# A change to a kernel

A Trainium2 kernel in raw Bass. Each change is traced through the code before it is run; then its result is given, and at the end why.

## The inputs

From the reference program:

~~~python
D_MODEL = 1024
BATCH = 1
SEQ = 1024
DEPTH = 2
DEC_BATCH = 8
DEC_SEQ = 1
PAST_LEN = 2048
PAGE_SIZE = 128
N_META = 16
QBLK = 128
N_BUCKETS = 32
MAX_DIST = 128
EPS = 1e-6
A_HEADS = 8
A_KV = 2
A_GROUP = A_HEADS // A_KV
A_DH = 64
A_DV = 2 * A_DH
A_WIDTH = A_HEADS * A_DV
B_HEADS = 4
B_DK = 128
B_DV = 128
B_WIDTH = B_HEADS * B_DV
B_QKV = 2 * B_HEADS * B_DK + B_WIDTH
CONV_W = 4
GDN_CHUNK = 64
C_HEADS = 8
C_KV = 2
C_GROUP = C_HEADS // C_KV
C_DH = 128
C_WIDTH = C_HEADS * C_DH
IDX_HEADS = 8
IDX_DIM = 64
TOPK_MAX = 256
N_BIAS_HEADS = A_HEADS
N_EVEN = (DEPTH + 1) // 2
N_ODD = DEPTH // 2
EVEN_COLS = (A_HEADS * 2 * A_DH, A_KV * 2 * A_DH, A_KV * A_DV, A_WIDTH, B_QKV, B_WIDTH, B_HEADS, B_HEADS)
ODD_COLS = (C_HEADS * C_DH, C_KV * C_DH, C_KV * C_DH, C_WIDTH, IDX_HEADS * IDX_DIM, IDX_DIM, IDX_HEADS)
kernel_name = 'hybrid_diffattn_gdn_dsa_step'
~~~

The reference program's inputs, by name, type and shape:

~~~text
x_prompt: float32 [1, 1024, 1024]
x_sample: float32 [8, 1, 1024]
cache_a_k: float32 [1, 160, 128, 2, 2, 64]
cache_a_v: float32 [1, 160, 128, 2, 128]
state_b_s: float32 [1, 8, 4, 128, 128]
state_b_conv: float32 [1, 8, 3, 1536]
cache_c_k: float32 [1, 160, 128, 2, 128]
cache_c_v: float32 [1, 160, 128, 2, 128]
cache_c_idx: float32 [1, 160, 128, 64]
page_table: int32 [8, 16]
meta: float32 [16, 1024]
bias_table: float32 [32, 8]
final_norm: float32 [1024]
norm_e: float32 [1, 1024]
w_in_e: float32 [1, 1024, 4616]
w_out_e: float32 [1, 1536, 1024]
lam_q1: float32 [1, 64]
lam_k1: float32 [1, 64]
lam_q2: float32 [1, 64]
lam_k2: float32 [1, 64]
subln_a: float32 [1, 128]
conv_b: float32 [1, 4, 1536]
a_log_b: float32 [1, 4]
dt_bias_b: float32 [1, 4]
norm_b: float32 [1, 128]
norm_o: float32 [1, 1024]
w_in_o: float32 [1, 1024, 3144]
w_out_o: float32 [1, 1024, 1024]
~~~

## The kernel

This version passes the check below. Parts that the changes do not touch are left out, as marked.

~~~python
from contextlib import ExitStack
import numpy as np
import concourse.bass as bass
import concourse.mybir as mybir
F32 = mybir.dt.float32
I32 = mybir.dt.int32
BF16 = mybir.dt.bfloat16
ALU = mybir.AluOpType
ACT = mybir.ActivationFunctionType
AX = mybir.AxisListType.X
P = 128
D = 1024
KC = D // P
N_META, SEQ, NB = 16, 1024, 8
L = N_META + SEQ
T = L + NB
FULL = L // P
TAIL = L - FULL * P
LAST = T - FULL * P
NT = FULL + 1
EPS = 1e-6
PAGE, N_PAGES = 128, 16
PAST = PAGE * N_PAGES
H, KV, G = 8, 2, 4
LAM_INIT = 0.8 - 0.6
B_H = 4
CONV = 4
TOPK = 256
NEG = -1e30
SAMPLE_ROW = 32
SLICES = [(0, 350), (350, 350), (700, 348)]
FAR = FULL * P + P - 1
# ... lines 33 to 47 left out
class Steps:
    def __init__(self, eng, sem, base=0):
        self.eng, self.sem, self.base, self.n = eng, sem, base, 0
    def after(self, ins):
        self.n += 1
        ins.then_inc(self.sem, 1)
        self.eng.wait_ge(self.sem, self.base + self.n)
# ... lines 55 to 58 left out
def front(nc, m, io, w, tok, next_load):
# ... lines 60 to 68 left out
    with ExitStack() as own:
        E = own.enter_context
        sb = lambda name, shape: E(nc.sbuf_tensor("fr_" + name, shape, F32))
# ... lines 72 to 77 left out
        s = {x: m.sem("fr_" + x) for x in names.split()}
# ... lines 79 to 314 left out
    rows = E(nc.sbuf_tensor(f"{tag}_rows", [P, 2, KC, P], F32)) if rows is None else rows
# ... lines 316 to 318 left out
        m.sem(f"{tag}_{x}") for x in ("rows", "product", "act_out", "dve_out"))
# ... lines 320 to 419 left out
        for part in parts:
# ... lines 421 to 469 left out
def feature_units(nc, m, w, first, dest, tag, w_in):
    tiles = dest.shape[1]
# ... lines 472 to 495 left out
def gate_programs(own, nc, m, io):
# ... lines 497 to 505 left out
    def load(sp):
# ... lines 507 to 510 left out
        sp.dma_start(m.gates[0:TAIL, FULL, :], m.tok[FULL * P:L, c0:c0 + 8]).then_inc(raw_in, 16)
# ... lines 512 to 525 left out
        steps = Steps(dve, step)
# ... lines 527 to 531 left out
        steps.after(nc.vector.scalar_tensor_tensor(out=x[:], in0=x[:], scalar=0.0, in1=e[:], op0=ALU.max,
                                                   op1=ALU.add))
        steps.after(nc.vector.scalar_tensor_tensor(out=m.gates[:, :, 0:4], in0=x[:], scalar=-1.0,
                                                   in1=head(rate[:]), op0=ALU.mult, op1=ALU.mult))
# ... lines 536 to 538 left out
def convolve_and_normalise(nc, m, io, w_in):
# ... lines 540 to 542 left out
    with ExitStack() as own:
# ... lines 544 to 548 left out
        ys = E(nc.sbuf_tensor("cv_ys", [P, 2, NF, NB], F32))
# ... lines 550 to 562 left out
        with nc.Block() as block:
# ... lines 564 to 621 left out
            def _(act):
# ... lines 623 to 628 left out
                nc.scalar.activation(m.mixT[:, :, L:T], ys[:, 0], ACT.Silu).then_inc(silued, 1)
                out = 0
                for f in range(NF):
                    act.wait_ge(conv_out, f + 1)
                    nc.scalar.activation(m.mixT[:, f, 0:L], y[:, f % 2], ACT.Silu).then_inc(silued, 1)
# ... lines 634 to 651 left out
            def _(dve):
# ... lines 653 to 658 left out
                for r in range(3):
                    steps.after(nc.vector.tensor_tensor(ys[:, 1], old[:, :, :, r], w(r), ALU.mult))
                    ins = nc.vector.tensor_tensor(ys[:, 0], ys[:, 0], ys[:, 1], ALU.add)
                    if r < 2:
                        steps.after(ins)
                ins.then_inc(sample_out, 1)
                dve.sem_inc(silued, 1)
                n0 = steps.n
                with dve.Fori(0, NF // 2) as i:
                    steps = Steps(dve, conv_step, 6 * i + n0)
                    for s in range(2):
# ... lines 670 to 674 left out
                        for k in range(1, CONV):
                            ins = nc.vector.scalar_tensor_tensor(out=y[:, s:s + 1, k:L], in0=x(0, L - k),
# ... lines 677 to 680 left out
                        ins.then_inc(conv_out, 1)
                dve.wait_ge(rooted, NS)
                nc.vector.reciprocal(root[:], root[:]).then_inc(inverse, 1)
                for j in range(NQK * NS):
                    n, (t0, tn) = j // NS, SLICES[j % NS]
                    dve.wait_ge(widened, j + 1)
                    part = m.mixT[:, n, t0:t0 + tn]
                    nc.vector.tensor_tensor(part, part, m.ps[:, WIDE[j % 2], 0:tn], ALU.mult).then_inc(scaled, 1)
                gates_dve(dve)
def delta_prompt(nc, m, io):
    HG = B_H // 2
    CHUNKS = [(c, c * P, P if c < FULL else TAIL) for c in range(NT)]
    with ExitStack() as own:
        E = own.enter_context
        sb = lambda name, shape: E(nc.sbuf_tensor("dp_" + name, shape, F32))
# ... lines 696 to 707 left out
        SUM, REST, TOTAL = 0, 1, 2
# ... lines 709 to 719 left out
        z = {x: m.sem("dp_" + x) for x in names.split()}
# ... lines 721 to 746 left out
        with nc.Block() as block:
# ... lines 748 to 808 left out
            def _(act):
# ... lines 810 to 815 left out
                def rows_of(c, C):
                    for g in both:
                        act.wait_ge(s[g]["turn_mm"], c + 1)
                        for h in range(HG):
# ... lines 820 to 823 left out
                            at = 4 + HG * g + h
# ... lines 825 to 1155 left out
class DeltaSamples:
    NS = NB * B_H
    SPREAD, OUT, SUMS, KS, GATE = (7, 6), 6, 7, 6, 7
    GATE_AT = 192
    def __init__(self, nc, m, io, E, wide, turned):
        sb = lambda name, shape: E(nc.sbuf_tensor("ds_" + name, shape, F32))
# ... lines 1162 to 1171 left out
        self.s = {x: m.sem("ds_" + x) for x in names.split()}
    def load(self, sp):
# ... lines 1174 to 1176 left out
        sp.dma_start(self.gate, m.tok[L:T, TOK_R:TOK_R + 512]).then_inc(s["in_"], 16)
# ... lines 1178 to 1191 left out
    def gates(self, pe):
        pe.wait_ge(self.s["rs_out"], 1)
        for h in range(B_H):
            at = self.GATE_AT + h * NB
# ... lines 1196 to 1223 left out
        V, m, s = self.nc.vector, self.m, self.s
        self.steps = steps = Steps(dve, s["own_step"])
# ... lines 1226 to 1233 left out
        V, s = self.nc.vector, self.s
# ... lines 1235 to 1242 left out
        V, m, s = self.nc.vector, self.m, self.s
# ... lines 1244 to 1257 left out
    def finish(self, dve):
        V, m, s, steps = self.nc.vector, self.m, self.s, self.steps
# ... lines 1260 to 1266 left out
        out = m.actT[:, H:H + B_H, L:T].rearrange("p h b -> p b h")
# ... lines 1268 to 1274 left out
def store_kv(sp, m, outs):
    for prompt, samples, rows in outs:
        sp.dma_start(prompt[0:FULL * P].rearrange("(t p) c -> p t c", p=P), rows[:, 0:FULL, :]).then_inc(m.s_out, 16)
        sp.dma_start(prompt[FULL * P:L], rows[0:TAIL, FULL, :]).then_inc(m.s_out, 16)
# ... lines 1279 to 1316 left out
def prompt_attention(nc, m, tok, diff, out_gain, outs):
    NC = 2 if diff else 1
    TURN = 2 if diff else 1
    tag = "aa" if diff else "ac"
    NEAR = 2 * P
    LATE = 6 if diff else 5
    with ExitStack() as own:
        E = own.enter_context
        sb = lambda name, shape: E(nc.sbuf_tensor(f"{tag}_{name}", shape, F32))
        bias = sb("bias", [P, H, NEAR])
        prob = sb("prob", [P, 2, NC, L])
        mix = sb("mix", [P, 2, L]) if diff else None
# ... lines 1329 to 1337 left out
        tiles = [] if diff else selected(m)
        if not diff:
            wmax = max(x.shape[-1] for x, _ in tiles)
            hits = E(nc.sbuf_tensor("ac_hits", [P, 2, wmax], BF16))
            equal, rank = sb("equal", [P, wmax]), sb("rank", [P, wmax])
            neg, count, left = sb("neg", [P, 1]), sb("count", [P, len(tiles)]), sb("left", [P, len(tiles)])
# ... lines 1344 to 1346 left out
        s = {x: m.sem(f"{tag}_{x}") for x in names.split()}
# ... lines 1348 to 1355 left out
        for n, (p, _) in enumerate(heads):
            for k, (w0, w1) in enumerate(chunks[n]):
# ... lines 1358 to 1367 left out
        def region(n, c, k, w0, w1):
            p = heads[n][0]
            bank = 2 * ((chunks_before[n] + k) % 2) + c if diff else p.regions[n % 2]
            at = bank * 512 - chunks[n][k][0]
            return m.ps[:].rearrange("p b c -> p (b c)")[0:p.R, at + w0:at + w1]
# ... lines 1373 to 1383 left out
        def marks_at(stage, first, count):
            at = {mark_head(j, first + k): (j, k) for j in range(len(tiles)) for k in range(count)}
            return lambda n: stage(*at[n]) if n in at else None
        with nc.Block() as block:
# ... lines 1388 to 1428 left out
            def _(pe):
# ... lines 1430 to 1435 left out
                def scores(n):
# ... lines 1437 to 1446 left out
                    for k, (w0, w1) in enumerate(chunks[n]):
# ... lines 1448 to 1450 left out
                        for c in range(NC):
                            half = slice(64 * c, 64 * c + 64)
# ... lines 1453 to 1497 left out
            def _(act):
                def exps(n):
                    p, h = heads[n]
                    for c in range(NC):
                        act.wait_ge(s["lowest"], NC * n + c + 1)
                        dst = prob[0:p.R, n % 2, c, 0:p.W]
                        nc.scalar.activation(dst, dst, ACT.Exp, scale=-1.0, bias=mx[0:p.R, n % 2, 2, c:c + 1],
                                             accum_out=den[0:p.R, n % 4, c:c + 1]).then_inc(s["exp_half"], 1)
                def copy_turned(n):
                    p, h = heads[n]
                    for k, (b0, bn) in enumerate(p.groups):
# ... lines 1509 to 1532 left out
                def restore(j, k=0):
                    x, rows = tiles[j]
                    nc.scalar.activation(x[0:rows], x[0:rows], ACT.Copy, scale=m.sign[0:rows, j:j + 1])\
                        .then_inc(s["restored"], 1)
                def write(j, k):
                    x, rows = tiles[j]
                    act.wait_ge(s["marked"], j + 1)
                    nc.scalar.activation(x[0:rows], hits[0:rows, j % 2, 0:x.shape[-1]], ACT.Identity, scale=-NEG,
# ... lines 1541 to 1547 left out
                pipeline(0, N, [(marks_at(lambda j, k: restore(j + 2) if j + 2 < len(tiles) else None, 6, 1), 0),
# ... lines 1549 to 1551 left out
            def _(dve):
# ... lines 1553 to 1556 left out
                def maxima(n):
                    p, h = heads[n]
                    near = max(0, p.q0 - P)
                    at = near - p.q0 + P
                    low = lambda j, c: mx[0:p.R, n % 2, j, c:c + 1]
                    out = lambda c, w0, w1: prob[0:p.R, n % 2, c, w0:w1]
                    bias_p = bias[0:p.R, h, at:at + p.W - near]
# ... lines 1564 to 1567 left out
                    if not diff and p.t >= 2:
# ... lines 1569 to 1571 left out
                        part = region(n, 0, 0, near, p.W)
                        nc.vector.tensor_tensor(part, part, bias_p, ALU.add).then_inc(s["near_out"], 1)
                        dve.wait_ge(s["near_out"], n - 2 * H + 1)
                        nc.vector.tensor_tensor_reduce(out=out(0, 0, p.W), in0=region(n, 0, 0, 0, p.W),
                                                       in1=m.chosen[p.t][0:p.R, 0:p.W], scale=-1.0, scalar=LOW,
                                                       op0=ALU.add, op1=ALU.min, accum_out=low(2, 0))\
                            .then_inc(s["lowest"], 1)
                        return
                    for k, (w0, w1) in enumerate(chunks[n]):
                        dve.wait_ge(s["scores_mm"], chunks_before[n] + k + 1)
                        far = min(w1, near)
                        for c in range(NC):
                            if far > w0:
                                if k:
                                    dve.wait_ge(s["far_out"], far_out[n, 0, c])
                                nc.vector.tensor_scalar(out(c, w0, far), region(n, c, k, w0, far), -1.0,
                                                        low(0, c) if k else LOW, ALU.mult, ALU.min,
                                                        accum_out=low(k, c)).then_inc(s["far_out"], 1)
                        if w1 < p.W:
                            continue
                        for c in range(NC):
# ... lines 1593 to 1595 left out
                            nc.vector.tensor_tensor_reduce(out=out(c, near, p.W), in0=region(n, c, k, near, p.W),
# ... lines 1597 to 1599 left out
                                                           accum_out=low(2, c)).then_inc(s["lowest"], 1)
# ... lines 1601 to 1617 left out
                def gated(p):
                    R, w = p.R, (slice(0, p.R), p.t % 2)
# ... lines 1620 to 1634 left out
                def mark(j, k):
                    x, rows = tiles[j]
                    w, done = x.shape[-1], MARK_OPS * j
                    G_, Q, K = hits[0:rows, j % 2, 0:w], equal[0:rows, 0:w], rank[0:rows, 0:w]
# ... lines 1639 to 1644 left out
                    elif k == 1:
                        V.tensor_scalar(G_, x[0:rows], t, None, ALU.is_gt, ALU.add, accum_out=count[0:rows, j:j + 1])\
                            .then_inc(s["mark_step"], 1)
                    elif k == 2:
                        dve.wait_ge(s["mark_step"], done + 2)
                        V.tensor_scalar(left[0:rows, j:j + 1], count[0:rows, j:j + 1], -1.0, float(TOPK), ALU.mult,
# ... lines 1651 to 1662 left out
class PageRing:
    QP = 4
    def __init__(self, m, cache_k, cache_v, slots, tag, per=N_PAGES):
# ... lines 1666 to 1674 left out
        self.split = N_PAGES // per
        self.k_units = 2 * (N_PAGES // self.QP) * self.split
        self.units = self.k_units + NB * self.split
    def page(self, eng, dst, cache, index, sem):
        at = eng.value_load(self.m.pages[0:1, index:index + 1], min_val=0, max_val=cache.shape[0] - 1)
        eng.dma_start(dst, cache[bass.ds(at, 1), :, :].rearrange("o t c -> t (o c)")).then_inc(sem, 16)
    def load_unit(self, eng, u, js, landed):
# ... lines 1682 to 1684 left out
        whole, first = u // self.split, self.per * (u % self.split)
        for k in js:
            dst, j = self.pages[:, slot, k, :], first + k
            if u < self.k_units:
                b, at = 2 * (j // self.QP) + whole % 2, self.QP * (whole // 2) + j % self.QP
                self.page(eng, dst, self.cache_k, b * N_PAGES + at, landed[slot])
            else:
                self.page(eng, dst, self.cache_v, whole * N_PAGES - self.k_units // self.split * N_PAGES + j,
# ... lines 1693 to 1697 left out
def last_tile_attention(nc, m, tok, diff, out_gain, ring, more=None):
    NC = 2 if diff else 1
    tag = "la" if diff else "lc"
    R, q0, W, NEAR = TAIL * G, FULL * P, L, P + TAIL
    SPANS = [(w, min(w + 512, W)) for w in range(0, W, 512)]
    PER = 5
    with ExitStack() as own:
        E = own.enter_context
        sb = lambda name, shape: E(nc.sbuf_tensor(f"{tag}_{name}", shape, F32))
# ... lines 1707 to 1714 left out
        s = {x: m.sem(f"{tag}_{x}") for x in names.split()}
        scores = lambda c, w0, w1: m.ps[:].rearrange("p b c -> p (b c)")[0:R, 3 * 512 * c + w0:3 * 512 * c + w1]
        by_head = lambda ap: ap.rearrange("p (r j) -> p j r", j=G)
        with nc.Block() as block:
            @block.sync
            def _(sp):
                sp.dma_start(sel[:], m.sel_tail).then_inc(s["sel_in"], 16)
                for r in range(TAIL):
                    rows = slice(r * G, r * G + G)
                    at = FAR - P - r
                    sp.dma_start(bias[rows], m.bias[:, at:at + NEAR].rearrange("(k j) e -> j k e", j=G))\
# ... lines 1726 to 1777 left out
            def _(act):
# ... lines 1779 to 1782 left out
                for n in range(KV):
                    for c in range(NC):
                        act.wait_ge(s["maxed"], NC * n + c + 1)
                        last = nc.scalar.activation(prob[:, c, :], scores(c, 0, W), ACT.Exp, bias=mx[:, c:c + 1],
                                                    accum_out=den[:, c:c + 1])
# ... lines 1788 to 1811 left out
            def _(dve):
# ... lines 1813 to 1818 left out
                for n in range(KV):
                    for c in range(NC):
                        k = NC * n + c + 1
                        dve.wait_ge(s["scores_mm"], k)
                        part = scores(c, W - NEAR, W)
                        V.tensor_tensor(part, part, bias[:, n, :], ALU.add).then_inc(s["near_out"], 1)
# ... lines 1825 to 1852 left out
def add_tail(nc, m, h, bank, step, step_sem):
    r = LAST
    for part in range(2):
        for j in range(2):
            row = 64 * part + 32 * j
            half = h[:, 512 * j:512 * j + 512]
            last = nc.vector.tensor_tensor(half, half, m.ps[row:row + r, bank + j, :], ALU.add)
            if part == 0:
# ... lines 1861 to 1863 left out
def project_tail(nc, m, wt, chunks, bank):
    half = chunks // 2
    for c in range(half):
        for side in range(2):
            for j in range(2):
                row, at = 64 * side + 32 * j, half * side + c
                last = nc.tensor.matmul(m.ps[row:row + LAST, bank + j, :], m.actT[:, at, FULL * P:FULL * P + LAST],
                                        wt(at)[:, j * 512:(j + 1) * 512], start=(c == 0), stop=(c == half - 1))
# ... lines 1872 to 1902 left out
def first_samples_and_middle(nc, m, io, tok, ring, w_in):
    CH, NC, RB, QP, COLS = 12, 2, 16, 4, 32
    RG, R, NO, PAIRS, RING = G * NC, NB * RB, NB * H, NB // 2, ring.slots
    K_UNITS, UNITS, N_PT = ring.k_units, ring.units, N_PAGES // QP
    BANK, OWN, GATES, TURN, FOLD, SUM, ROWS = 4, 6, 7, (6, 7), 6, 7, 2
# ... lines 1908 to 1911 left out
    with ExitStack() as own:
        E = own.enter_context
        sb = lambda name, shape: E(nc.sbuf_tensor(f"fm_{name}", shape, F32))
# ... lines 1915 to 1918 left out
        prob = sb("prob", [R, PAST + NB])
        probT, newT = sb("probT", [P, N_PAGES, NO]), sb("newT", [P, NO])
        part = sb("part", [P, 2, KV * P])
# ... lines 1922 to 1936 left out
        s = {x: m.sem("fm_" + x) for x in names.split()}
# ... lines 1938 to 1949 left out
        with nc.Block() as block:
            @block.sync
            def _(sp):
# ... lines 1953 to 1960 left out
                sp.dma_start(vnew[0:NB], tok[L:T, TOK_V:TOK_V + KV * P]).then_inc(s["small_in"], 16)
                sp.dma_start(gate[:], tok[L:T, TOK_G:TOK_G + D]).then_inc(s["small_in"], 16)
# ... lines 1963 to 2015 left out
                sp.dma_start(index[FULL * P:L, :], k_tok[0:TAIL, FULL, :]).then_inc(m.s_out, 16)
# ... lines 2017 to 2027 left out
            def _(pe):
                extra = dict(stop=True, skip_group_check=True)
# ... lines 2030 to 2055 left out
                def own_keys(_):
                    pe.wait_ge(s["small_in"], 16 * n_small)
                    nc.tensor.matmul(m.ps[0:R, 3, 512 - PAGE:512], sel_h[:], near[:, 0:PAGE], start=False, **extra)
                    nc.tensor.matmul(m.ps[0:R, OWN, 0:NB], sel_b[:], own_mask[:], start=True, stop=True)
                    nc.tensor.matmul(m.ps[0:R, OWN, 0:NB], sel_h[:], near[:, PAGE:PAGE + 1].to_broadcast([H, NB]),
                                     start=False, **extra)
                    for b in range(NB):
                        for g in range(KV):
                            row = COLS * (b // 2)
                            last = nc.tensor.matmul(m.ps[row:row + COLS, OWN, 0:NB], qz[:, KV * b + g, :],
                                                    m.kT[:, g, L:T], start=False, **extra)
                    last.then_inc(s["last_mm"], 1)
                    delta.gates(pe)
                    for n in range(H):
                        at = 64 + n * NB
                        last = nc.tensor.transpose(m.ps[:, GATES, at:at + NB], gate[:, n * P:(n + 1) * P],
                                                   m.ident[0:NB, 0:NB])
                    last.then_inc(s["gate_mm"], 1)
                def turn(j):
# ... lines 2075 to 2083 left out
                    else:
                        last = nc.tensor.transpose(m.ps[0:NB, TURN[j % 2], 0:R], prob[:, PAST:PAST + NB],
                                                   m.ident[0:R, 0:R])
                    last.then_inc(s["pt_mm"], 1)
                def values(v):
# ... lines 2089 to 2095 left out
                    quad = slice(COLS * (b // 4), COLS * (b // 4) + COLS)
# ... lines 2097 to 2105 left out
                def folded(b):
                    pe.wait_ge(s["part_out"], b + 1)
                    for g in range(KV):
                        at, col = b * H + g * G, b % 4 * H + g * G
                        last = nc.tensor.matmul(m.ps[:, FOLD, at:at + G], part[:, b % 2, g * P:(g + 1) * P],
                                                fold[:, col:col + G], start=True, stop=True)
# ... lines 2112 to 2116 left out
                def rows(t):
# ... lines 2118 to 2121 left out
                    for c in range(KC):
                        last = nc.tensor.transpose(m.ps[:, ROWS + c // 4, (c % 4) * P:(c % 4) * P + r],
# ... lines 2124 to 2153 left out
                for c in range(KC):
                    for k, (t0, tn) in enumerate(SLICES):
# ... lines 2156 to 2167 left out
                for t in range(NT):
                    r = tile_rows(t)
                    last = nc.tensor.transpose(m.ps[0:r, ROWS, 8 * t:8 * t + 8], wT[:, t * P:t * P + r],
# ... lines 2171 to 2173 left out
            def _(act):
# ... lines 2175 to 2178 left out
                def norm(t):
# ... lines 2180 to 2183 left out
                    nc.scalar.activation(scaled[0:r, t % 2], h[t][0:r], ACT.Square, accum_out=ss[0:r, t:t + 1])\
# ... lines 2185 to 2191 left out
                def exps(_):
                    act.wait_ge(s["maxed"], 1)
                    nc.scalar.activation(prob[:, 0:PAST], keys, ACT.Exp, bias=mx[:, 0:1], accum_out=den[:, 0:1])
                    nc.scalar.activation(prob[:, PAST:], m.ps[0:R, OWN, 0:NB], ACT.Exp, bias=mx[:, 0:1],
                                         accum_out=den[:, 1:2]).then_inc(s["exped"], 1)
# ... lines 2197 to 2216 left out
                for k, (t0, tn) in enumerate(SLICES):
                    nc.scalar.copy(wT[:, t0:t0 + tn], m.ps[32 * k:32 * k + 8, FOLD, 0:tn]).then_inc(s["w_out"], 1)
            @block.vector
            def _(dve):
# ... lines 2221 to 2226 left out
                for side in range(2):
                    for g in range(KV):
                        at = RB * side + RG * g
                        dst = qz5[:, :, side, g, at:at + RG].rearrange("p a (h c) -> p a h c", c=NC)
                        src = m.qT[:, G * g:G * g + G, L:T].rearrange("p h (a q) -> p a h q", q=2)[:, :, :, side]
# ... lines 2232 to 2236 left out
                def half(x):
# ... lines 2238 to 2240 left out
                    at = h[t][:, 512 * j:512 * j + 512]
                    V.tensor_tensor(at, at, m.ps[:, BANK + j, :], ALU.add).then_inc(s["added"], 1)
# ... lines 2243 to 2272 left out
                def parts(v):
# ... lines 2274 to 2279 left out
                    V.tensor_copy(part[:, b % 2, :], m.ps[:, b % 2, 0:KV * P]).then_inc(s["part_out"], 1)
# ... lines 2281 to 2284 left out
                def copy(t):
# ... lines 2286 to 2289 left out
                    src = m.ps[:, ROWS:ROWS + 2, :].rearrange("p a (b c) -> p (a b) c", c=P)[:, :, 0:r]
# ... lines 2291 to 2298 left out
                def rooted(_):
                    dve.wait_ge(s["rs_out"], 1)
                    steps.after(V.reciprocal(rs[:], rs[:]))
                    V.tensor_tensor(m.actT[:, 0:H, L:T].rearrange("p h b -> p b h"),
# ... lines 2303 to 2326 left out
                V.tensor_copy(m.w_tok[:, 0:FULL, :], m.ps[:, ROWS, 0:8 * FULL].rearrange("p (t c) -> p t c", c=8))
                V.tensor_copy(m.w_tok[0:LAST, FULL, :], m.ps[0:LAST, ROWS, 8 * FULL:8 * NT])
# ... lines 2329 to 2341 left out
def last_samples_and_ending(nc, m, io, tok, ring, w_in):
    CH, RB, QP, COLS = 8, 16, 4, 32
    R, NO, PAIRS, RING = NB * RB, NB * H, NB // 2, ring.slots
    K_UNITS, UNITS, N_PT = ring.k_units, ring.units, N_PAGES // QP
    BANK, OWN, GATES, TURN, FOLD = 4, 6, 7, (6, 7), 6
    order = last_order(K_UNITS, RING)
    with ExitStack() as own:
        E = own.enter_context
        sb = lambda name, shape: E(nc.sbuf_tensor(f"le_{name}", shape, F32))
        qz, vnew = sb("qz", [P, NB * KV, COLS]), sb("vnew", [P, KV * P])
        sel_b = sb("sel_b", [SAMPLE_ROW + NB, R])
        sel_h, fold = sb("sel_h", [H, R]), sb("fold", [P, COLS])
        near = sb("near", [H, PAGE + 1])
        prob = sb("prob", [R, PAST + NB])
# ... lines 2356 to 2361 left out
        part = m.chosen[FULL - 4][:, 0:2 * KV * P].rearrange("p (a c) -> p a c", a=2)
# ... lines 2363 to 2368 left out
        s = {x: m.sem("le_" + x) for x in names.split()}
# ... lines 2370 to 2377 left out
        with nc.Block() as block:
            @block.sync
            def _(sp):
# ... lines 2381 to 2384 left out
                for k in range(2):
                    c0 = TOK_G + 4 * P * k
                    sp.dma_start(gate[k], tok[L:T, c0:c0 + 4 * P]).then_inc(s["small_in"], 16)
# ... lines 2388 to 2428 left out
            def _(pe):
                extra = dict(stop=True, skip_group_check=True)
# ... lines 2431 to 2454 left out
                def own_keys(_):
                    pe.wait_ge(s["small_in"], 16 * (n_small))
                    nc.tensor.matmul(m.ps[0:R, 3, 512 - PAGE:512], sel_h[:], near[:, 0:PAGE], start=False, **extra)
                    for j in range(4):
                        nc.tensor.matmul(m.ps[0:R, j, :], sel_b[:], m.chosen_last[:, 512 * j:512 * j + 512],
                                         start=False, **extra)
                    nc.tensor.matmul(m.ps[0:R, OWN, 0:NB], sel_b[:], m.chosen_last[:, PAST:PAST + NB], start=True,
                                     stop=True)
                    nc.tensor.matmul(m.ps[0:R, OWN, 0:NB], sel_h[:], near[:, PAGE:PAGE + 1].to_broadcast([H, NB]),
                                     start=False, **extra)
                    for b in range(NB):
                        for g in range(KV):
                            row = COLS * (b // 2)
                            last = nc.tensor.matmul(m.ps[row:row + COLS, OWN, 0:NB], qz[:, KV * b + g, :],
                                                    m.kT[:, g, L:T], start=False, **extra)
# ... lines 2470 to 2474 left out
                def turn(j):
# ... lines 2476 to 2484 left out
                    else:
                        last = nc.tensor.transpose(m.ps[0:NB, TURN[j % 2], 0:R], prob[:, PAST:PAST + NB],
                                                   m.ident[0:R, 0:R])
                    last.then_inc(s["pt_mm"], 1)
                def values(b):
# ... lines 2490 to 2495 left out
                    quad = slice(COLS * (b // 4), COLS * (b // 4) + COLS)
# ... lines 2497 to 2503 left out
                def folded(b):
                    pe.wait_ge(s["part_out"], b + 1)
                    for g in range(KV):
                        at, col = b * H + g * G, b % 4 * H + g * G
                        last = nc.tensor.matmul(m.ps[:, FOLD, at:at + G], part[:, b % 2, g * P:(g + 1) * P],
                                                fold[:, col:col + G], start=True, stop=True)
# ... lines 2510 to 2517 left out
            def _(act):
# ... lines 2519 to 2521 left out
                def norm(t):
                    r = tile_rows(t)
                    act.wait_ge(s["added"], 2 * min(t, FULL - 1) + 2 + (t == FULL))
                    nc.scalar.activation(squares[0:r], h[0:r, t, :], ACT.Square, accum_out=ss[0:r, t:t + 1])\
# ... lines 2526 to 2529 left out
                def exps(_):
                    act.wait_ge(s["maxed"], 1)
                    nc.scalar.activation(prob[:, 0:PAST], keys, ACT.Exp, bias=mx[:, 0:1], accum_out=den[:, 0:1])
                    nc.scalar.activation(prob[:, PAST:], m.ps[0:R, OWN, 0:NB], ACT.Exp, bias=mx[:, 0:1],
                                         accum_out=den[:, 1:2]).then_inc(s["exped"], 1)
# ... lines 2535 to 2540 left out
            def _(dve):
# ... lines 2542 to 2547 left out
                for side in range(2):
                    for g in range(KV):
                        at = RB * side + G * g
                        src = m.qT[:, G * g:G * g + G, L:T].rearrange("p h (a q) -> p a h q", q=2)[:, :, :, side]
                        last = V.tensor_copy(qz5[:, :, side, g, at:at + G], src)
# ... lines 2553 to 2562 left out
                def half(x):
# ... lines 2564 to 2566 left out
                    at = h[:, t, 512 * j:512 * j + 512]
                    V.tensor_tensor(at, at, m.ps[:, BANK + j, :], ALU.add).then_inc(s["added"], 1)
# ... lines 2569 to 2591 left out
                def parts(b):
# ... lines 2593 to 2595 left out
                    V.tensor_copy(part[:, b % 2, :], m.ps[:, b % 4, 0:KV * P]).then_inc(s["part_out"], 1)
                def out(_):
                    dve.wait_ge(s["o_out"], 1)
                    dve.wait_ge(s["gate_out"], 1)
                    V.tensor_tensor(m.actT[:, 0:H, L:T].rearrange("p h b -> p b h"),
# ... lines 2601 to 2613 left out
def index_scores(nc, m, io):
    HI, PAIRS, COLS, RB = 8, NB // 2, 32, 16
    SP_PAGES, ACT_PAGES = range(0, 6), range(6, 11)
    POOL_PAGES = range(11, N_PAGES)
    with ExitStack() as own:
        E = own.enter_context
        sb = lambda name, shape: E(nc.sbuf_tensor("ix_" + name, shape, F32))
        w, causal = m.w_tok, sb("causal", [P, P])
        r = sb("relu", [P, 4, L])
# ... lines 2623 to 2625 left out
        relu = sb("relu_s", [P, PAST + NB])
        names = ("w_in dots relued w_scaled summed step cleared padded small_in pages_sp pages_act pages_pool "
                 "zeroed swapped qs_out wz_out dots_s relued_s summed_s")
        s = {x: m.sem("ix_" + x) for x in names.split()}
        tiles = [t for t in range(NT) if t * P >= TOPK]
        pairs = [(t, a) for t in tiles for a in range(HI // 2)]
        ci = io["cache_c_idx"]
        def shape(t):
# ... lines 2634 to 2638 left out
        def dots(n, parity, c, c1):
            R, W = shape(pairs[n][0])
            return m.ps[0:R, bank(n, parity) + c // 512, 0:c1 - c]
        def load_page(eng, p, q, j, sem):
            index = (2 * p + q) * N_PAGES + j
            at = eng.value_load(m.pages[0:1, index:index + 1], min_val=0, max_val=ci.shape[0] - 1)
            eng.dma_start(pages[64 * q:64 * q + 64, p, j, :],
                          ci[bass.ds(at, 1), :, :].rearrange("o d t -> d (o t)")).then_inc(sem, 16)
        with nc.Block() as block:
# ... lines 2648 to 2669 left out
            def _(pe):
                pe.wait_ge(s["small_in"], 16 * (3 + NB))
                nc.tensor.matmul(m.ps[:, 7, 0:4 * NB].rearrange("p (a b) -> p a b", b=NB), swap[:], m.qiT[:, :, L:T],
                                 start=True, stop=True).then_inc(s["swapped"], 1)
                for n, (t, a) in enumerate(pairs):
                    R, W = shape(t)
# ... lines 2676 to 2681 left out
                    for c in range(0, W, 512):
                        c1 = min(c + 512, W)
                        for parity in range(2):
                            rows = slice(64 * parity, 64 * parity + 64)
# ... lines 2686 to 2698 left out
                for p in range(PAIRS):
                    last = nc.tensor.matmul(m.ps[COLS * p:COLS * p + COLS, 7, 0:NB], qs[:, p, :], m.kiT[:, L:T],
# ... lines 2701 to 2709 left out
            def _(act):
                mine = [(p, q, j) for p in range(PAIRS) for q in range(2) for j in ACT_PAGES]
                assert len(mine) <= 2 * len(pairs)
                for n, (t, a) in enumerate(pairs):
                    R, W = shape(t)
                    act.wait_ge(s["dots"], n + 1)
                    for parity in range(2):
# ... lines 2717 to 2719 left out
                        at = bank(n, parity)
                        src = m.ps[0:R, at:at + (W + 511) // 512, :].rearrange("p a b -> p (a b)")[:, 0:W]
# ... lines 2722 to 2731 left out
            def _(dve):
                dve.memset(wcol[:], 0.0).then_inc(s["zeroed"], 1)
                dve.memset(qs[:], 0.0).then_inc(s["zeroed"], 1)
                for t in tiles:
                    R, W = shape(t)
                    if t == FULL:
                        dve.memset(m.chosen_last[:], 0.0).then_inc(s["padded"], 1)
                        dve.wait_ge(s["padded"], 1)
                        dve.memset(m.chosen_last[0:R, W:], -float(np.finfo(np.float32).max))
# ... lines 2741 to 2743 left out
                dve.wait_ge(s["zeroed"], 2)
                dve.wait_ge(s["swapped"], 1)
                for q in range(2):
                    rows = slice(64 * q, 64 * q + 64)
                    for parity in range(2):
                        own = m.qiT[rows, :, L:T] if parity == q else \
                            m.ps[rows, 7, 0:4 * NB].rearrange("p (a b) -> p a b", b=NB)
                        src = own.rearrange("p a (b q) -> p b a q", q=2)[:, :, :, q]
                        dst = qs[rows, :, RB * q:RB * q + HI].rearrange("p b (a x) -> p b a x", x=2)[:, :, :, parity]
                        last = nc.vector.tensor_copy(dst, src)
                last.then_inc(s["qs_out"], 1)
                nc.vector.tensor_scalar(wz[:], own16[:], wcol[:, 0:1], None, ALU.mult).then_inc(s["wz_out"], 1)
                for k, t in enumerate(tiles):
                    R, W = shape(t)
                    d = m.chosen[t][0:R, W - R:W]
                    if k == 0:
                        dve.wait_ge(s["w_in"], 16)
                        dve.wait_ge(s["small_in"], 16 * (3 + NB))
                        nc.vector.tensor_scalar(w[:, 0:FULL], w[:, 0:FULL], float(HI) ** -0.5, None, ALU.mult)
                        nc.vector.tensor_scalar(w[0:TAIL, FULL], w[0:TAIL, FULL], float(HI) ** -0.5, None, ALU.mult)\
                            .then_inc(s["w_scaled"], 1)
                        dve.wait_ge(s["w_scaled"], 1)
                    nc.vector.tensor_tensor(d, d, causal[0:R, 0:R], ALU.add).then_inc(s["step"], 1)
                dve.wait_ge(s["step"], len(tiles))
                for n, (t, a) in enumerate(pairs):
                    R, W = shape(t)
                    for parity in range(2):
                        head = 2 * n + parity
                        dve.wait_ge(s["relued"], head + 1)
                        if head:
                            dve.wait_ge(s["summed"], head)
                        nc.vector.scalar_tensor_tensor(out=m.chosen[t][0:R, :], in0=r[0:R, head % 4, 0:W],
                                                       scalar=w[0:R, t, 2 * a + parity:2 * a + parity + 1],
                                                       in1=m.chosen[t][0:R, :], op0=ALU.mult, op1=ALU.add)\
                            .then_inc(s["summed"], 1)
                for j in range(4):
                    dve.wait_ge(s["summed_s"], j + 1)
                    nc.vector.tensor_copy(m.chosen_s[:, 512 * j:512 * j + 512], m.ps[0:NB, (4, 5, 6, 0)[j], :])
                dve.wait_ge(s["summed_s"], 5)
                nc.vector.tensor_tensor(m.chosen_s[:, PAST:], m.ps[0:NB, 1, 0:NB], own_mask[:], ALU.add)
def selected(m):
    return [(m.chosen[t], P) for t in range(FULL) if t * P >= TOPK] + [(m.chosen_last, SAMPLE_ROW + NB)]
def choose(nc, m, io):
    tiles = selected(m)
    NTL = len(tiles)
    BITS = 31
    with ExitStack() as own:
        E = own.enter_context
        sb = lambda name, shape, dt=F32: E(nc.sbuf_tensor("ch_" + name, shape, dt))
        wmax = max(x.shape[-1] for x, _ in tiles)
# ... lines 2794 to 2799 stand in the diff
        bits_in, step, loop_step = (m.sem("ch_" + x) for x in ("bits_in", "step", "loop"))
        def load_bits(sp):
            sp.dma_start(bits[:], m.bits).then_inc(bits_in, 16)
            sp.dma_start(next_bits[:], m.next_bits).then_inc(bits_in, 16)
        def search(dve):
# ... lines 2805 to 2812 stand in the diff
                                            accum_out=count[0:r, j:j + 1]))
            steps.after(V.tensor_scalar(below[:], count[:], float(TOPK), None, ALU.is_lt))
            steps.after(V.tensor_scalar(sign[:], below[:], -2.0, 1.0, ALU.mult, ALU.add))
            steps.after(V.tensor_tensor(need[:], below[:], extra[:], ALU.mult))
            steps.after(V.tensor_scalar(need[:], need[:], float(TOPK), None, ALU.add))
# ... lines 2818 to 2831 stand in the diff
                                                     in1=flip[:], op0=ALU.bitwise_xor, op1=ALU.bitwise_xor))
                assert steps_i.n == LOOP
            V.tensor_tensor(thresh[:], cand[:].bitcast(F32), sign[:], ALU.mult)
        w = io["w_in_o"][0]
        f_load, f_pe, f_act, _, f_out = feature_programs(own, nc, m, w, [(0, H, m.qT)], "pf1", False, float(P) ** -0.5,
                                                          m.pf1_in)
        t_load, t_store, t_pe, t_act, t_turn, t_keys = token_programs(
            own, nc, m, w, GATE_COLS + KV_COLS, m.tok1, "ptg", False,
            m.kT.rearrange("p a b -> p (a b)")[:, 0:2 * KC * P].rearrange("p (s c n) -> p s c n", s=2, c=KC), m.kv_rows)
        def clear(dve):
            dve.memset(m.kv_rows[:, FULL, :], 0.0).then_inc(m.kv_cleared, 1)
        run(nc, [load_bits, t_load, f_load, t_store], [f_pe, f_out, t_pe, t_turn], [f_act, t_act, t_keys],
            [clear, search])
INPUTS = ['x_prompt', 'x_sample', 'cache_a_k', 'cache_a_v', 'state_b_s', 'state_b_conv', 'cache_c_k', 'cache_c_v',
          'cache_c_idx', 'page_table', 'meta', 'bias_table', 'final_norm', 'norm_e', 'w_in_e', 'w_out_e', 'lam_q1',
          'lam_k1', 'lam_q2', 'lam_k2', 'subln_a', 'conv_b', 'a_log_b', 'dt_bias_b', 'norm_b', 'norm_o', 'w_in_o',
          'w_out_o']
def buckets():
    d = FAR - np.arange(BIAS_W)
    n = np.maximum(d, 0)
    nf = np.maximum(n, 1).astype(np.float32)
    large = 16 + (np.log(nf / 16) / np.log(128 / 16) * 16).astype(np.int32)
    bucket = np.where(n < 16, n, np.minimum(large, 31))
    out = np.zeros((33, BIAS_W), np.float32)
    out[bucket, np.arange(BIAS_W)] = d >= 0
    out[32] = d < 0
    return out
def constants():
    i = np.arange(P)
    row, col = i[:, None], i[None, :]
    masks = [row <= col, row > col, row // 8 == col // 8]
    masks += [(row // (2 * b) == col // (2 * b)) & (row // b % 2 == 0) & (col // b % 2 == 1) for b in (8, 16, 32, 64)]
    return {"c_ident": np.eye(P, dtype=np.float32),
            "c_buckets": buckets(),
            "c_sel_b1": np.repeat(np.eye(SAMPLE_ROW + NB)[:, SAMPLE_ROW:], 2 * H, 1).astype(np.float32),
            "c_sel_b2": np.repeat(np.eye(NB), 2 * H, 1).astype(np.float32),
            "c_sel_h1": np.tile(np.eye(H, 2 * H), (1, NB)).astype(np.float32),
            "c_fold": np.tile(np.eye(32), (4, 1)).astype(np.float32),
            "c_sel_h2": np.tile(np.repeat(np.eye(H), 2, 1), (1, NB)).astype(np.float32),
            "c_own_mask": (NEG * (1 - np.eye(NB))).astype(np.float32),
            "c_causal": (NEG * (i[None, :] > i[:, None])).astype(np.float32),
            "c_bits": np.tile(2.0 ** (30 - np.arange(31)), (P, 1)).astype(np.float32),
            "c_next_bits": np.tile(np.array([1 << (29 - k) if k < 30 else 0 for k in range(31)]), (P, 1))
            .astype(np.int32),
            "c_sel_tail": np.repeat(np.eye(TAIL), G, 1).astype(np.float32),
            "c_pick": np.tile(np.eye(2 * B_H).reshape(1, -1), (P, 1)).astype(np.float32),
            "c_spread": (np.repeat(np.eye(2 * B_H), P, 1) * np.repeat([P ** -0.5, 1.0], B_H)[:, None])
            .astype(np.float32),
            "c_own16": (8 ** -0.5 * np.repeat(np.eye(NB), 16, 0)).astype(np.float32),
            "c_swap": np.roll(np.eye(P), 64, 0).astype(np.float32),
            "c_flip": np.eye(P, dtype=np.float32)[::-1].copy(),
            "c_parity": (i[:, None] % 2 == np.arange(2)).astype(np.float32),
            "c_halves": np.concatenate([i[:, None] // 64 == np.arange(2), np.ones((P, 1))], 1).astype(np.float32),
            "c_delta_masks": np.stack(masks, 1).astype(np.float32)}
OUTPUTS = {
    "y_prompt": (1, SEQ, D), "y_sample": (NB, 1, D),
    "pa_k": (1, 1, L, KV, 2, 64), "pa_v": (1, 1, L, KV, P), "pb_s": (1, 1, B_H, P, P), "pb_conv": (1, 1, 3, 1536),
    "pc_k": (1, 1, L, KV, P), "pc_v": (1, 1, L, KV, P), "pc_idx": (1, 1, L, 64),
# ... lines 2890 to 2894 left out
def build(nc, io):
    with ExitStack() as ctx:
# ... lines 2897 to 2909 left out
        dram = lambda name, shape: nc.dram_tensor(name, shape, F32, kind="Internal").ap()
# ... lines 2911 to 2921 left out
        m.pages = E(nc.sbuf_tensor("pages", [1, NB * N_PAGES], I32))
# ... lines 2923 to 2942 left out
        with ExitStack() as delta:
            m.mixT = delta.enter_context(nc.sbuf_tensor("b_qkvT", [P, 12, T], F32))
# ... lines 2945 to 2972 left out
        with ExitStack() as layer:
            E1 = layer.enter_context
            widths = {t: t * P + P for t in range(FULL) if t * P >= TOPK}
            m.chosen = {t: E1(nc.sbuf_tensor(f"c_chosen{t}", [P, w], F32)) for t, w in widths.items()}
            m.chosen_last = E1(nc.sbuf_tensor("c_chosen_last", [SAMPLE_ROW + NB, PAST + NB], F32))
            m.chosen[FULL] = m.chosen_last[0:TAIL, 0:L]
            m.chosen_s = m.chosen_last[SAMPLE_ROW:SAMPLE_ROW + NB, :]
# ... lines 2980 to 2994 left out
def keys_by_feature(cache):
    pages = np.asarray(cache)[0]
    pages = pages.reshape(pages.shape[0], PAGE, KV, P)
    return pages.transpose(0, 3, 2, 1).reshape(-1, P, KV * PAGE)
def lay_out(nc, inputs):
    aps, arrays = {}, {}
    consts = constants()
    inputs = {**inputs, "cache_a_k": keys_by_feature(inputs["cache_a_k"]),
              "cache_c_k": keys_by_feature(inputs["cache_c_k"]),
              "cache_c_idx": np.asarray(inputs["cache_c_idx"])[0].transpose(0, 2, 1)}
    for name in INPUTS + list(consts):
        a = np.ascontiguousarray(consts[name] if name in consts else inputs[name])
        arrays[name + "_dram"] = a
        aps[name] = nc.dram_tensor(name + "_dram", a.shape, mybir.dt.from_np(a.dtype), kind="ExternalInput").ap()
    for name, shape in OUTPUTS.items():
        aps[name] = nc.dram_tensor(name + "_dram", shape, F32, kind="ExternalOutput").ap()
# ... lines 3011 to 3019 left out
~~~

## The check

Each version is built for the chip and then run in the instruction-level simulator with its race detector on. The run must end, and the outputs must be finite and agree with the reference within bounds. A version can fail by a data race, a semaphore race, a deadlock, NaN or inf, wrong values, a read of memory that it has not written, or a refusal by the build. The simulator fills memory that was never written with NaN and refuses most reads of bytes that still belong to an earlier tile.

## Change 1, to the kernel above

~~~diff
--- before.py
+++ after.py
@@ -2794,6 +2794,8 @@
         hits = sb("hits", [P, wmax], BF16)
         count, need, below, extra = (sb(x, [P, NTL]) for x in ("count", "need", "below", "extra"))
         sign, thresh = m.sign, m.thresh
+        ROWS, OTHER, HALF, TAIL_HALF = SAMPLE_ROW + NB, 64, (PAST + NB) // 2, L // 2
+        split, part = sb("split", [OTHER + ROWS, HALF]), sb("part", [OTHER + ROWS, 1])
         cand, flip = sb("cand", [P, NTL], I32), sb("flip", [P, NTL], I32)
         bits = sb("bits", [P, BITS])
         next_bits = sb("next", [P, BITS], I32)
@@ -2805,8 +2807,10 @@
             steps = Steps(dve, step)
             V = nc.vector
             dve.memset(count[:], 0.0)
+            dve.memset(split[:], -float(np.finfo(np.float32).max))
             for j, (x, r) in enumerate(tiles):
                 dve.memset(extra[:, j:j + 1], float(x.shape[-1] + 1 - 2 * TOPK))
+            dve.memset(extra[0:TAIL, NTL - 1:NTL], float(L + 1 - 2 * TOPK))
             steps.after(dve.memset(cand[:], 1 << (BITS - 1)))
             for j, (x, r) in enumerate(tiles):
                 steps.after(V.tensor_scalar(hits[0:r, 0:x.shape[-1]], x[0:r], 0.0, None, ALU.is_ge, ALU.add,
@@ -2818,14 +2822,25 @@
             for j, (x, r) in enumerate(tiles):
                 last = V.tensor_scalar(x[0:r], x[0:r], sign[0:r, j:j + 1], None, ALU.mult)
                 steps.after(last)
+            col = slice(NTL - 1, NTL)
+            for rows, n in ((slice(0, TAIL), TAIL_HALF), (slice(SAMPLE_ROW, ROWS), HALF)):
+                for k in range(2):
+                    at = slice(OTHER * k + rows.start, OTHER * k + rows.stop)
+                    V.tensor_copy(split[at, 0:n], m.chosen_last[rows, n * k:n * k + n])
+            steps.after(V.tensor_copy(need[OTHER:OTHER + ROWS, col], need[0:ROWS, col]))
             dve.wait_ge(bits_in, 32)
-            LOOP = NTL + 3
+            LOOP = NTL + 4
             with dve.Fori(0, BITS) as i:
                 steps_i = Steps(dve, loop_step, LOOP * i)
-                for j, (x, r) in enumerate(tiles):
+                steps_i.after(V.tensor_scalar(hits[0:OTHER + ROWS, 0:HALF], split[:], cand[0:OTHER + ROWS, col].bitcast(F32),
+                                              None, ALU.is_ge, ALU.add, accum_out=part[:]))
+                for j, (x, r) in enumerate(tiles[:-1]):
                     ins = V.tensor_scalar(hits[0:r, 0:x.shape[-1]], x[0:r], cand[0:r, j:j + 1].bitcast(F32), None,
                                           ALU.is_ge, ALU.add, accum_out=count[0:r, j:j + 1])
                     steps_i.after(ins)
+                for at in (slice(0, ROWS), slice(OTHER, OTHER + ROWS)):
+                    ins = V.tensor_tensor(count[at, col], part[0:ROWS], part[OTHER:OTHER + ROWS], ALU.add)
+                steps_i.after(ins)
                 steps_i.after(V.tensor_tensor(below[:], count[:], need[:], ALU.is_lt))
                 steps_i.after(V.tensor_scalar(flip[:], below[:], bits[:, bass.ds(i, 1)], None, ALU.mult))
                 steps_i.after(V.scalar_tensor_tensor(out=cand[:], in0=cand[:], scalar=next_bits[:, bass.ds(i, 1)],
~~~

### Trace

1. The hunks, in order.
 - Hunk 1: names `ROWS`=40, `OTHER`=64, `HALF`=1028 and `TAIL_HALF`=520. New SBUF tensors are `split` [104, 1028] F32 and `part` [104, 1] F32.
 - Hunk 2: a memset of `split`, and a second memset on `extra[0:TAIL, NTL-1:NTL]`.
 - Hunk 3a, before the loop: four `tensor_copy` into `split`, one copy of `need` rows 0..39 to rows 64..103, and `LOOP = NTL + 4`.
 - Hunk 3b, in the loop: a count over `split` into `part`, the tile loop shortened to `tiles[:-1]`, and two `tensor_tensor` adds into `count[at, col]`.

2. Sizes. L=1040, FULL=8, TAIL=16. `selected` gives t=2..7 plus `chosen_last` [40, 2056], so NTL=7 and `col` is column 6. `split` adds 4112 bytes per partition and `part` 4. The total of SBUF in this scope cannot be formed, since many tensors are created in left-out lines.

3. `extra` for tail rows: is 529 right? Flipped rows use `need` = extra + 256.
 - Before, tail rows needed 1801 of 2056. Their 1016 columns past L hold -FLT_MAX and turn into +FLT_MAX on a flip, so 785 real values were needed.
 - Now 529 + 256 = 785 out of the 1040 columns copied to `split`.
 - The unflipped need stays 256, and padding adds nothing to it. Both cases agree with the old threshold.

4. Order of the two `extra` memsets. The loop's last trip issues `dve.memset(extra[:, j:j + 1], ...)` with j=6 on all 128 partitions. The next instruction is `dve.memset(extra[0:TAIL, NTL - 1:NTL], ...)`, on the same bytes of partitions 0..15. Does a wait stand between them? None does: the first `steps.after` comes later, on `cand`. `index_scores` puts `dve.wait_ge(s["padded"], 1)` between two overlapping memsets of `chosen_last`. The Trainium skill says the flush after a Vector operation is not a visibility fence and shows it for reads after writes; for two overlapping writes it does not say. So this is an unordered write pair that the race detector may report.

5. `split` writes. The memset of `split` precedes several `steps.after` waits, so the later copies are ordered after it.
 - The copies go to partitions 0..15 and 64..79 (columns 0..519, from `chosen_last` columns 0..519 and 520..1039), then 32..39 and 96..103 (columns 0..1027, from 0..1027 and 1028..2055).
 - They start at 0, 64, 32 and 96, and none spans past its quadrant. They are disjoint.
 - Their source was last written by the sign multiplication, which `steps.after(last)` waits for.
 - Every other byte of `split` is -FLT_MAX, so no NaN is read.
 The wait after the `need` copy covers them, as the existing code does with `count` and `extra` behind the `cand` memset.

6. `need[64:104, col]` copied from rows 0..39: source and destination are disjoint, and `need` was waited for after its last write. Rows 64..103 of `cand` start at 1<<30 from the full memset, so they equal rows 0..39. Each trip writes the same count to both row groups, so `below`, `flip` and `cand` stay equal in both. Rows 40..63 carry `count`=0 from the memset and feed nothing.

7. Loop counts. Trip 0: 1 (split) + 6 (tiles 0..5) + 1 (second add) + 3 (`below`, `flip`, `cand`) = 11 = NTL + 4. `assert steps_i.n == LOOP` holds. Trip 15 starts at base 165 and trip 30 at 330, ending at 341. The waits match. `hits` is rewritten each step behind a wait.

8. Operands of the split count. `split[:]` starts at partition 0, `cand[0:104, col].bitcast(F32)` at 0, `hits` and `part` at 0. Legal starts, one tensor input and one pointer scalar in the same quadrant. The count is at most 1028 per row, held in F32 in `part`, so it is exact.

9. Operands of the add: `V.tensor_tensor(count[at, col], part[0:ROWS], part[OTHER:OTHER + ROWS], ALU.add)`. `in0` is SBUF at partition 0, `in1` is SBUF at partition 64. Are two SBUF inputs with different start partitions allowed? The Trainium skill's Vector engine page names `tensor_tensor` among the instructions whose SBUF input start partitions the compiler back end compares, and says it refuses the instruction with NCC_IBIR297 when they differ. Here 0 differs from 64 in both adds, on both values of `at`. Neither input lies in PSUM, so no exemption applies. The printed old adds with a differing start, such as `add_tail`'s, take one input from PSUM; this one does not. The version breaks an operand rule of the build.

10. Would these adds also hang? The first add has inputs in quadrants 0 and 2. The second follows with no wait, but its output starts in quadrant 2 against the first's quadrant 0, so by the page's model it is held and the pair is not exposed. After it comes `steps_i.after(ins)`. The hang clause does not fire; the refusal does not depend on it.

11. The two adds write disjoint rows of `count`, and both only read `part`, which was waited for several steps earlier. The next trip rewrites `part` behind four waits. `thresh` for rows 0..39 comes from `cand` and `sign` as before. The arithmetic would give the intended thresholds.

12. Weighing. The algorithm, counts and initial values close. Two faults remain. The `tensor_tensor` with SBUF inputs at partitions 0 and 64 is certain on every schedule and is met at the build. The overlapping memsets on `extra` are a possible race, met only if the build lets the adds through. The forecast is that the build refuses the operands of the add.

Verdict before the run: the build refuses it (chance of passing: 10 in 100).

### Result

The version failed with a data race.

~~~text
RaceCondition: Single-core race (core 0)
WRITE(ch_extra) without proper synchronization with prior op WRITE(ch_extra) which is DVE instruction #1362, but this WRITE is only synchronized with DVE instructions through #1352.
Prior Instruction I-16534 : DVE Memset out=[dt.float32@ch_extra_set+6:[[7, 128], [1, 1]]] mode=Const constant=1153507328 
Current Instruction I-16535 : DVE Memset out=[dt.float32@ch_extra_set+6:[[7, 16], [1, 1]]] mode=Const constant=1141129216 
~~~

## Trying a fix

Step 4 found this: I-16534 is the j=6 memset over 128 partitions (1545), I-16535 the tail memset over 16 (529), synchronized only through #1352, short of #1362. Moving the tail memset behind the `cand` wait supplies the missing order without another semaphore step.

~~~diff
--- before.py
+++ after.py
@@ -2811,6 +2811,6 @@
             for j, (x, r) in enumerate(tiles):
                 dve.memset(extra[:, j:j + 1], float(x.shape[-1] + 1 - 2 * TOPK))
+            steps.after(dve.memset(cand[:], 1 << (BITS - 1)))
             dve.memset(extra[0:TAIL, NTL - 1:NTL], float(L + 1 - 2 * TOPK))
-            steps.after(dve.memset(cand[:], 1 << (BITS - 1)))
             for j, (x, r) in enumerate(tiles):
                 steps.after(V.tensor_scalar(hits[0:r, 0:x.shape[-1]], x[0:r], 0.0, None, ALU.is_ge, ALU.add,
~~~

The wait for the `cand` memset also covers the earlier `extra` memsets, and the count steps that follow cover the moved one before `need` reads it. No semaphore count or space changes. The remaining risk is the pair of adds with SBUF inputs at partitions 0 and 64, which step 9 expected to be refused; a race reported during the run suggests that this build accepted them. The loop's counts and waits close, so a pass is likelier. Chance of passing: 77 in 100.

The patched version passed the check.

The run confirms that the race on `extra` is gone and that no other fault shows in this check; the patched version was not run on a chip. The patch cures the fault: the 529 memset now issues after a wait that was already there, with no step added and nothing of the change given up.

## Why change 1 failed

The deciding rule comes from the message: issue order on the Vector engine does not order two overlapping writes; the second needs a wait or an explicit drain that covers the first. Before the change each column of `extra` had a single memset, so these writes were disjoint and needed no order among themselves.

Whether a chip would be harmed is not settled. The Trainium skill's Vector engine page reports stale reads after same-engine writes, and no run here shows a lost memset. If the 529 were lost, a flipped tail row would need 1801 rather than 785.

The trace in hindsight. Step 4 found the exact pair but called it one the detector "may report". No wait in the program ordered the pair on any schedule, so the race was certain in the check.

Step 12 ranked above it the refusal that step 9 forecast for `V.tensor_tensor(count[at, col], part[0:ROWS], part[OTHER:OTHER + ROWS], ALU.add)`. The failing version got past the build to a race report, and the patched version passes with these adds unchanged. The page's NCC_IBIR297 is a refusal by the compiler back end, and this check did not raise it. Steps 9 and 12 assumed, unchecked, that the check's build includes that refusal.

Step 10's answer on the hang stands under the page's model: the second add is held. The printed `dve.wait_ge(s["padded"], 1)` between overlapping memsets, quoted in step 4, pointed to the race before the run.

To carry over. When a change adds a Vector write to bytes that an earlier write on the same engine also covers, check for a semaphore wait or an explicit drain between the two that covers the earlier write, and rank the absence of both as a certain race report in this check.
